# A change to a kernel

A Trainium2 kernel in raw Bass. Each change is traced through the code before it is run; then its result is given, and at the end why.

## The inputs

From the reference program:

~~~python
D_MODEL = 1024
BATCH = 1
SEQ = 1024
DEPTH = 2
DEC_BATCH = 8
DEC_SEQ = 8
PAST_LEN = 1024
PAGE_SIZE = 128
N_EVEN = (DEPTH + 1) // 2
N_ODD = DEPTH // 2
H_A = 8
HD_A = 64
W_A = H_A * HD_A
H_B = 8
BW_B = 64
W_B = H_B * BW_B
CONV_B = 4
C_LRU = 8.0
H_C = 8
CW_C = 128
W_C = H_C * CW_C
CHUNK = 128
D_FF = 3 * D_MODEL
CONV_F = 3
Q_BLOCK = 128
EPS = 1e-6
D_IN_EVEN = 3 * W_A + 2 * W_B
kernel_name = "stickbreak_rglru_chunkmlp_convffn_step"
~~~

The reference program's inputs, by name, type and shape:

~~~text
x_prompt: float32 [1, 1024, 1024]
x_sample: float32 [8, 8, 1024]
cache_k: float32 [1, 80, 128, 8, 64]
cache_v: float32 [1, 80, 128, 8, 64]
state_lru_h: float32 [1, 8, 512]
state_lru_conv: float32 [1, 8, 3, 512]
state_ffn_conv: float32 [2, 8, 2, 3072]
page_table: int32 [8, 8]
g_mix: float32 [2, 1024]
g_ffn: float32 [2, 1024]
w_in_even: float32 [1, 1024, 2560]
g_q: float32 [1, 64]
g_k: float32 [1, 64]
sb_bias: float32 [1, 8]
w_conv_lru: float32 [1, 4, 512]
b_conv_lru: float32 [1, 512]
w_rgate: float32 [1, 8, 64, 64]
b_rgate: float32 [1, 8, 64]
w_igate: float32 [1, 8, 64, 64]
b_igate: float32 [1, 8, 64]
lru_lambda: float32 [1, 8, 64]
w_out_even: float32 [1, 1024, 1024]
w_in_odd: float32 [1, 1024, 2048]
g_v: float32 [1, 1024]
w_spatial: float32 [1, 8, 128, 128]
b_spatial: float32 [1, 8, 128]
w_out_odd: float32 [1, 1024, 1024]
w_gate: float32 [2, 1024, 3072]
w_up: float32 [2, 1024, 3072]
w_ffn_conv: float32 [2, 3, 3072]
b_ffn_conv: float32 [2, 3072]
w_down: float32 [2, 3072, 1024]
~~~

## The kernel

This version passes the check below. Parts that the changes do not touch are left out, as marked.

~~~python
from contextlib import ExitStack
import concourse.bass as bass
from concourse import mybir
F32 = mybir.dt.float32
F32R = mybir.dt.float32r
BF16 = mybir.dt.bfloat16
ACT = mybir.ActivationFunctionType
ALU = mybir.AluOpType
P = 128
D = 1024
KT = D // P
SEQ = 1024
NSEQ, SLEN = 8, 8
NS = NSEQ * SLEN
CH = 364
T = 3 * CH
USED = SEQ + NS
PAGE, PAGES = 128, 8
# ... lines 19 to 21 left out
EPS = 1e-6
MASKED = -1.0e30
class Order:
    def __init__(self, eng, sem):
        self.eng, self.sem, self.base, self.k = eng, sem, 0, 0
        self.last = None
    def did(self, inst):
        inst.then_inc(self.sem, 1)
        self.k += 1
        self.last = (self.sem, self.base + self.k)
    def raises(self, inst, sem, value):
        inst.then_inc(sem, 1)
        self.last = (sem, value)
    def after(self):
        self.eng.wait_ge(*self.last)
# ... lines 37 to 42 left out
class Weights:
    def __init__(self, nc, ctx):
        self.raw = ctx.enter_context(nc.sbuf_tensor("w_raw", [P, 2, D], F32))
        self.hi = ctx.enter_context(nc.sbuf_tensor("w_hi_part", [P, 2, D], F32R))
        self.lo = ctx.enter_context(nc.sbuf_tensor("w_lo_part", [P, 2, D], F32R))
# ... lines 48 to 50 left out
        self.s_hi = ctx.enter_context(nc.semaphore("slab_hi_ready"))
        self.s_lo = ctx.enter_context(nc.semaphore("slab_lo_ready"))
        self.used = ctx.enter_context(nc.semaphore("slab_used"))
    def load(self, sp, n, par, src):
        sp.wait_ge(self.s_lo, n + 1)
        dst = self.raw[:, par, :]
        if len(src.shape) == 3:
            dst = dst.rearrange("p (k m) -> p k m", k=src.shape[1])
        sp.dma_start(dst, src).then_inc(self.in1 if par else self.in0, 16)
# ... lines 60 to 64 left out
    def split_hi_at(self, act, n, half, raw, dst, free):
        act.wait_ge(self.in1 if raw else self.in0, 16 * (half + 1))
        act.wait_ge(*free)
        act.activation(dst, self.raw[:, raw, :], ACT.Copy).then_inc(self.s_hi, 1)
# ... lines 69 to 86 left out
def dense(pe, bank, pairs, x_ready=None):
    last = len(pairs) - 1
# ... lines 89 to 92 left out
        for step, (w, x) in enumerate(((w_hi, x_hi), (w_lo, x_hi), (w_hi, x_lo))):
# ... lines 94 to 100 left out
        def sb(name, shape, dt=F32):
            return ctx.enter_context(nc.sbuf_tensor(name, shape, dt))
        self.x = sb("x_residual", [P, KT, T])
        self.rb = sb("rms_scale", [P, T])
        self.ident = sb("identity", [P, P])
        self.ones = sb("all_ones", [P, P])
# ... lines 107 to 113 left out
        def sb(name, shape, dt=F32):
# ... lines 115 to 121 left out
        self.bias = sb("stick_bias", [P, 8])
# ... lines 123 to 135 left out
class Load:
    def __init__(self, core, xs, prow, crow, hrow, sm):
        self.core, self.xs, self.prow, self.crow, self.hrow, self.sm = core, xs, prow, crow, hrow, sm
# ... lines 139 to 160 left out
    def small_rows(self, pool):
# ... lines 162 to 176 left out
        pool.dma_start(self.core.bias[:, :], dr["sb_bias"].to_broadcast((P, 8))).then_inc(small_in, 16)
    def gpsimd(self, pool):
        core, w, const_ready, masks_ready = self.core, self.core.w, self.const_ready, self.masks_ready
        pool.sem_inc(w.s_lo, 2)
        pool.memset(core.ident[:, :], 0.0).then_inc(const_ready, 1)
        pool.memset(core.ones[:, :], 1.0).then_inc(const_ready, 1)
# ... lines 183 to 204 left out
        core, xs = self.core, self.xs
# ... lines 206 to 221 left out
        core = self.core
# ... lines 223 to 230 left out
    def copy_group(self, eng, copy, n, done):
# ... lines 232 to 234 left out
        copy(self.core.x[:, 4 * g:4 * g + 4, t * P:t * P + rows],
             self.core.ps[:, n % 6, :].rearrange("p (q c) -> p q c", q=4)[:, :, 0:rows]).then_inc(done, 1)
# ... lines 237 to 251 left out
    def exp_act(self, act):
        act.wait_ge(self.dve_step, 2)
        act.activation(self.sm[:, 2, :], self.sm[:, 1, :], ACT.Exp, scale=-1.0).then_inc(self.exp_ready, 1)
    def vector(self, dve):
        core = self.core
# ... lines 257 to 270 left out
        core, sm, exp_ready = self.core, self.sm, self.exp_ready
# ... lines 272 to 302 left out
class Norm:
    def __init__(self, core, ctx, tag, act_hi, act_lo, sums, squares, gain):
        self.core, self.hi, self.lo, self.sums, self.sq, self.gain = core, act_hi, act_lo, sums, squares, gain
# ... lines 306 to 309 left out
    def split_act(self, act, before):
        for k in range(KT):
            before(k)
            act.activation(self.hi[:, k, :], self.core.x[:, k, :], ACT.Copy,
                           scale=self.gain(k)).then_inc(self.s_hi, 1)
    def squares_act(self, act):
        for k in range(KT):
            if k >= 3:
                act.wait_ge(self.s_sum, k - 2)
            dst = self.sums[:, :] if k == 0 else self.sq[k % 2]
            act.activation(dst, self.core.x[:, k, :], ACT.Square).then_inc(self.s_sq, 1)
# ... lines 321 to 331 left out
    def sums_pe(self, pe):
        pe.wait_ge(self.s_sum, KT - 1)
        for c in range(3):
            if c == 2:
                pe.wait_ge(self.s_root, 1)
            pe.matmul(self.core.ps[:, 6 + c % 2, 0:CH], self.core.ones[:, :], self.sums[:, c * CH:(c + 1) * CH],
                      start=True, stop=True).then_inc(self.s_mm, 1)
    def roots_act(self, act, first):
        act.preload_act_table_set("natural_log_exp_and_others")
        first(act)
        for c in range(3):
            act.wait_ge(self.s_mm, c + 1)
            act.activation(self.core.rb[:, c * CH:(c + 1) * CH], self.core.ps[:, 6 + c % 2, 0:CH], ACT.Ln,
                           scale=1.0 / D, bias=EPS).then_inc(self.s_root, 1)
        act.wait_ge(self.s_root, 3)
        act.activation(self.core.rb[:, :], self.core.rb[:, :], ACT.Exp, scale=-0.5).then_inc(self.s_rb, 1)
# ... lines 348 to 353 left out
SIDE = (
    (("x", 0), ("split", "q"), ("root", -1), ("gelu", -1)),
    (("x", 1), ("scan", -1)),
    (("x", 2), ("q", 0), ("out", -1)),
    (("q", 1), ("split", "k"), ("conv", 0)),
    (("q", 2), ("conv", 1), ("square", "q")),
    (("k", 0), ("split", "v"), ("qs", 0), ("qs", 1), ("qs", 2), ("k", 1), ("scale", "q")),
    (("k", 2), ("norm", "q"), ("r", 0), ("i", 0), ("square", "k")),
    (("v", 0), ("split", "g"), ("r", 1), ("i", 1), ("r", 2), ("i", 2)),
    (("v", 1), ("vt", 0), ("ks", 0), ("ks", 1), ("ks", 2), ("scale", "k"), ("decay", 0)),
    (("g", 0), ("vt", 1), ("norm", "k"), ("gain", 0)),
    (("v", 2), ("g", 1), ("kt", 0), ("kt", 1)),
    (("g", 2), ("split", "x"), ("vt", 2), ("kt", 2)),
)
LANES = 3
def side_items(step):
    for slot, items in enumerate(SIDE):
        for kind, which in items:
            group = step + 1
            if kind in ("root", "gelu", "scan", "out"):
                group = step
            if kind == "split":
                if which == "x":
                    group += 1
                if group > 4 or (group == 4 and which not in "xq") or (group == 0 and which in "xq"):
# ... lines 379 to 385 stand in the diff
    units = []
    for pair in range(4):
        for qb in range(8):
            n = (qb + 1) * P
            if n <= 512:
                units.append((pair, qb, 0, n, True, True, True))
            else:
                units.append((pair, qb, 512, n - 512, True, True, False))
                units.append((pair, qb, 0, 512, False, False, True))
    return units
def cached_items(slot):
    u, part = (slot - 1) // 3, (slot - 1) % 3
    if not 0 <= u < 4:
        return []
    keys = [[("K", 2 * u + a, 2 * c + h) for c in range(4) for h in range(2)] for a in range(2)]
    done = u > 0
# ... lines 402 to 409 stand in the diff
    per = len(units) // 4
    u = per * step + slot
    first = [("L", u, 0), ("L", u, 1)] if 0 <= u < len(units) else []
    turned = [("T", u - 1, 0), ("T", u - 1, 1)] if u > 0 else []
    opened = [("O", u - 1, 0)] if u > 0 and units[u - 1][5] else []
    items = [(kind, which, group) for s, kind, which, group in side_items(step) if s == slot]
    if step < 3 or slot == 0:
        return first + turned + items + opened
    items = cached_items(slot)
    return first + items[0:4] + turned + items[4:] + opened
class BankTable:
    def __init__(self, units):
        self.bank, self.before, self.at, self.emptied, self.edges = {}, {}, {}, {}, []
        last, count = {}, dict(lane=0, ring=0, tail=0, dve=0, act=0, filled=0, closed=0)
        edges = 0
        for u in units:
            edges += 2 * (not u[4])
            self.edges.append(edges)
        order = [(step, key) for step in range(-1, 4) for slot in slots_of(step)
                 for key in slot_order(step, slot, units)]
        order += [(3, ("W", 3, h)) for h in range(3)]
        for step, key in order:
            kind, n, h = key
# ... lines 433 to 447 stand in the diff
                    continue
                for half in range(2):
                    self.bank["Z", n // 2, half] = 3 + half
                    self.before["Z", n // 2, half] = last.get(3 + half)
                    last[3 + half] = ("Z", n // 2, half)
                    self.emptied["Z", n // 2, half] = (("kept_s", n + 2), ("taken_s", n + 2))
                continue
            else:
                continue
            self.bank[key], self.before[key] = bank, last.get(bank)
            last[bank] = key
# ... lines 459 to 461 left out
            if kind == "L":
                self.emptied[key] = (("kept", 2 * n + h + 1), ("taken", 2 * n + h + 1))
            elif kind == "O":
# ... lines 465 to 471 left out
            elif kind != "N":
                count["act"] += 2 if kind in ("vt", "kt") and n == 2 else 1
                self.emptied[key] = (("act", count["act"]),)
def phase_even(core, mix, k_sample, spill):
    core.phase = "_even"
# ... lines 477 to 480 left out
    KEYS, NEW = PAGES * PAGE, PAGES * PAGE + SLEN
    with ExitStack() as ctx:
        def sb(name, shape, dt=F32):
            return ctx.enter_context(nc.sbuf_tensor(name, shape, dt))
# ... lines 485 to 492 left out
        keep = [[keep_all[:, 512 * (2 * s + h):512 * (2 * s + h + 1)] for h in range(2)] for s in range(2)]
        take_all = sb("take_then_weights", [P, 4, 512])
        take = [[take_all[:, 2 * s + h, :] for h in range(2)] for s in range(2)]
# ... lines 496 to 504 left out
        nbias = sb("minus_stick_bias", [P, 8])
# ... lines 506 to 508 left out
        wtr_s = spare[:, 0, 0:PAGES * P].rearrange("p (g r) -> p g r", g=PAGES)
        keep_s, take_s = xb[:, 0:NEW], flat(vtok[0][:, :, :])[:, 0:NEW]
        qd = nb[:, 0:4 * NSEQ * 32].rearrange("p (c s r) -> p c s r", c=4, s=NSEQ)
        table = sb("page_table", [1, NSEQ * PAGES], mybir.dt.int64)
# ... lines 513 to 522 left out
        with ExitStack() as rows:
            def row_buffer(name, shape):
                return rows.enter_context(nc.sbuf_tensor(name, shape, F32))
# ... lines 526 to 530 left out
        vp = sb("v_pages", [P, 2, PAGES, 512])
# ... lines 532 to 543 left out
        kept, taken, scanned, edged, weighted, pv_done, o_out = (sem(n) for n in (
            "kept", "taken", "scanned", "edged", "weighted", "pv_done", "o_out"))
# ... lines 546 to 556 left out
        emptied_by = dict(dve=read_dve, act=read_act, kept=kept, taken=taken, o_out=o_out, st_ready=st_ready,
# ... lines 558 to 561 left out
        def bank(key, a, b, rows=P):
            return core.ps[0:rows, banks.bank[key], a:b]
        def lane(key):
            a, b = CUT[key[1]]
            return bank(key, 0, b - a)
        def wait_filled(eng, key):
            eng.wait_ge(filled, banks.at[key])
# ... lines 569 to 574 left out
        def _(sp):
# ... lines 576 to 602 left out
            def store_keys(j, chunks):
                cols = slice(j * P, (j + 1) * P)
                for c in chunks:
                    wait_emptied(sp, ("kt", c, j))
                    slot = (3 * j + c) % 2
                    if c < 2:
                        sp.dma_start(k_rows[:, 3 * c:3 * c + 3, cols], kst[:, slot, :, :]).then_inc(k_out[slot], 16)
                    else:
                        sp.dma_start(k_rows[:, 6:8, cols], kst[:, slot, 0:2, :]).then_inc(k_out[slot], 16)
                        sp.dma_start(k_new[:, cols], kst[0:NS, slot, 2, :]).then_inc(k_out[slot], 16)
# ... lines 613 to 617 left out
            for j in range(4):
                for kind in "kvg":
                    slab(kind, j)
                if j == 0:
                    sp.dma_start(table[:, :], dr["page_table"].rearrange("(o s) p -> o (s p)", o=1)).then_inc(tab_in, 16)
                    for r in range(16):
                        head = 2 * (r // 4) + r % 2
                        sp.dma_start(row_bias[8 * r:8 * r + 8, 0:1],
                                     dr["sb_bias"][:, head:head + 1].to_broadcast((8, 1))).then_inc(bias_in, 16)
                    sp.wait_ge(made, 6)
                    for r in range(1, 16):
                        sp.dma_start(cst[8 * r:8 * r + 8, :], cst[0:8, :]).then_inc(cst_in, 16)
                    for c in range(1, 4):
                        sp.dma_start(own[32 * c:32 * c + 32, :, :], own[0:32, :, :]).then_inc(own_in, 16)
                slab("x", j + 1)
                slab("q", j + 1)
                if j < 3:
                    gates(j + 1)
                store_keys(j, range(3 if j < 3 else 2))
# ... lines 637 to 646 stand in the diff
                    s = 2 * u + half
                    if u:
# ... lines 649 to 657 stand in the diff
                for a in range(2):
                    s = 2 * u + a
                    if u:
                        sp.wait_ge(pv_s, s - 1)
                    for pg in range(PAGES):
                        sp.dma_start(vp[:, a, pg, :],
                                     v_cache[bass.ds(number.pop((s, pg)), 1)].rearrange("o t c -> (o t) c")
                                     ).then_inc(v_in[a], 16)
                if u == 0:
# ... lines 667 to 672 stand in the diff
            key_pages(0, 1)
            for u in range(4):
                if u < 3:
                    key_pages(u + 1, 0)
                value_pages(u)
                if u < 3:
                    key_pages(u + 1, 1)
            sp.wait_ge(st_ready, 1)
# ... lines 681 to 693 left out
        def in_order(step, slot):
            return slot_order(step, slot, units)
        @block.tensor
        def _(pe):
# ... lines 698 to 700 left out
            def project(key, middle=None):
# ... lines 702 to 708 left out
                for k in range(KT):
# ... lines 710 to 712 left out
                    for s, (wt, xt) in enumerate(((w.hi, act_hi), (w.lo, act_hi), (w.hi, act_lo))):
                        mm = pe.matmul(bank(key, 0, b - a), wt[:, n % 2, col], xt[:, k, a:b], start=k == 0 and s == 0,
                                       stop=k == KT - 1 and s == 2)
                mm.then_inc(filled, 1)
            def first_slab():
                w.wait_ready(pe, 0)
                for k in range(KT):
                    pe.wait_ge(norm.s_lo, k + 1)
                    col = slice(k * P, (k + 1) * P)
                    for s, (wt, xt) in enumerate(((w.hi, act_hi), (w.lo, act_hi), (w.hi, act_lo))):
                        for c, (a, b) in enumerate(CUT_USED):
                            mm = pe.matmul(bank(("x", c, 0), 0, b - a), wt[:, 0, col], xt[:, k, a:b],
# ... lines 725 to 741 left out
            def rows(key):
# ... lines 743 to 748 left out
                for q, (t, m) in enumerate(tiles_of(c)):
                    src = vt[:, q * P:q * P + m] if kind == "vt" else kt[group % 2][:, t * P:t * P + m]
                    mm = pe.transpose(bank(key, q * P, (q + 1) * P, m), src, core.ident[:, :])
                mm.then_inc(filled, 1)
            def logits(u):
                pair, qb, lo, n, diagonal, _, _ = units[u]
                if u % PER == 0:
                    pe.wait_ge(normed, 2 * pair + 2)
                for h in range(2):
                    b = h * HD
                    key = ("L", u, h)
                    free(key)
                    mm = pe.matmul(bank(key, 0, n), mix[b:b + HD, pair, qb * P:(qb + 1) * P],
                                   kt[pair % 2][b:b + HD, lo:lo + n], start=True, stop=not diagonal,
                                   skip_group_check=True)
                    if not diagonal:
                        mm.then_inc(filled, 1)
                if diagonal:
                    for h in range(2):
                        pe.matmul(bank(("L", u, h), n - P, n), core.ident16[:, :], core.unseen[:, :], start=False,
                                  stop=True, skip_group_check=True).then_inc(filled, 1)
            def weights(u):
                n = units[u][3]
                for h in range(2):
# ... lines 773 to 777 left out
                    for q in range(n // P):
                        mm = pe.transpose(bank(key, q * P, (q + 1) * P), take[u % 2][h][:, q * P:(q + 1) * P],
# ... lines 780 to 782 left out
            def values(u):
                pair, qb, lo, n, _, opens, closes = units[u]
                if u % PER == 0:
                    wait_emptied(pe, ("vt", 2, pair))
# ... lines 787 to 815 left out
            def cached_logits(s):
                u, a = s // 2, s % 2
                wait_emptied(pe, ("K", s, 6))
                wait_emptied(pe, ("K", s, 7))
                pe.wait_ge(qd_ready, 5)
                for h in range(2):
                    if a == 0:
                        free(("Z", u, h))
# ... lines 824 to 828 left out
            def new_logits():
                free(("N", 0, 0))
# ... lines 831 to 833 left out
                pe.matmul(new, core.ident[:, :], cst[:, 0:8].unsqueeze(1).to_broadcast((P, 4, 8)),
# ... lines 835 to 841 left out
            def cached_weights(u, part):
                key = ("W", u, part)
                free(key)
                pe.wait_ge(w_ready, u + 1)
                if part == 2:
                    mm = pe.transpose(bank(key, 0, P, SLEN), take_s[:, KEYS:NEW], core.ident[:, :])
                else:
                    for g in range(4):
                        pg = 4 * part + g
                        mm = pe.transpose(bank(key, g * P, (g + 1) * P), take_s[:, pg * P:(pg + 1) * P],
                                          core.ident[:, :])
                mm.then_inc(filled, 1)
            def cached_values(u):
# ... lines 855 to 858 left out
                wait_emptied(pe, ("W", u, 2))
                for a in range(2):
                    pe.wait_ge(v_in[a], 128 * (u + 1))
                    pe.wait_ge(vn_in[a], 16 * (u + 1))
                    for pg in range(PAGES):
                        for c in range(4):
                            pe.matmul(core.ps[32 * c:32 * c + 32, 7, a * P:(a + 1) * P],
                                      wtr_s[:, pg, 32 * c:32 * c + 32], vp[:, a, pg, c * P:(c + 1) * P],
                                      start=pg == 0, stop=False, skip_group_check=True)
# ... lines 868 to 880 left out
            for step in range(-1, 4):
                for slot in slots_of(step):
                    u = PER * step + slot
                    pending = u > 0 and step < 3
                    for key in in_order(step, slot):
                        kind, which, part = key
                        if kind == "L" and part == 0:
                            logits(which)
                        elif kind == "T" and part == 0 and step == 3:
                            weights(which)
                        elif kind in SLABS:
                            if (kind, part) == ("x", 0):
                                continue
# ... lines 894 to 905 left out
                        elif kind == "N":
                            new_logits()
                        elif kind == "K":
                            cached_keys(which, part)
                        elif kind == "Z":
                            cached_logits(which)
                        elif kind == "W":
                            cached_weights(which, part)
                        elif kind == "V":
                            cached_values(which)
                        elif kind == "F":
                            cached_finish(which)
                    if u > 0:
                        values(u - 1)
            for part in range(3):
                cached_weights(3, part)
            cached_values(3)
            cached_finish(3)
        @block.scalar
        def _(act):
            intake.scalar(act)
            norm.split_act(act, lambda k: intake.columns_ready(act, k))
# ... lines 928 to 934 stand in the diff
                if u >= 2:
                    wait_filled(act, ("T", u - 2, 1))
# ... lines 937 to 949 stand in the diff
                if u:
                    act.wait_ge(pv_done, u)
                act.copy(wtr[:, 0, 0:n], bank(("T", u, 0), 0, n)).then_inc(read_act, 1)
            def split(which, group):
                n = slab_number(which, group)
                before = n - 2
                w.split_hi(act, n, n // 2, n % 2, (filled, banks.at[SLABS[before % GROUP], 2, before // GROUP]))
            def rows(key):
                kind, c, group = key
                wait_filled(act, key)
                src = bank(key, 0, 3 * P).rearrange("p (t c) -> p t c", c=P)
                if kind == "vt":
                    dst = vtok[group % 2][:, 3 * c:3 * c + 3, :]
# ... lines 963 to 965 left out
                else:
                    dst = kst[:, (3 * group + c) % 2, :, :]
                    if 3 * group + c >= 2:
                        act.wait_ge(*k_out_before(group, c))
                if c < 2:
                    act.copy(dst, src).then_inc(read_act, 1)
                else:
                    act.copy(dst[:, 0:2, :], src[:, 0:2, :]).then_inc(read_act, 1)
                    act.copy(dst[0:NS, 2, :], src[0:NS, 2, :]).then_inc(read_act, 1)
            def cached_keys(s, part):
                wait_filled(act, ("K", s, part))
# ... lines 977 to 980 left out
                act.copy(ktr[:, part // 2, 0:512], bank(("K", s, part), 0, 512)).then_inc(read_act, 1)
            def cached_sigmoids(u):
                z = core.ps[:, 3:5, :]
                if u:
                    wait_filled(act, ("W", u - 1, 2))
# ... lines 986 to 990 left out
                act.activation(keep_s[:, KEYS:NEW], zn[:, u, :], ACT.Sigmoid, scale=-0.125, bias=row_bias[:, 1:2]
                               ).then_inc(kept_s, 1)
                act.activation(take_s[:, KEYS:NEW], zn[:, u, :], ACT.Sigmoid, scale=0.125, bias=row_bias[:, 0:1]
                               ).then_inc(taken_s, 1)
                act.wait_ge(qk_done, 2 * u + 2)
                act.activation(keep_s[:, 0:KEYS].rearrange("p (h k) -> p h k", h=2), z, ACT.Sigmoid,
                               scale=-0.125, bias=row_bias[:, 1:2]).then_inc(kept_s, 1)
                act.activation(take_s[:, 0:KEYS].rearrange("p (h k) -> p h k", h=2), z, ACT.Sigmoid,
                               scale=0.125, bias=row_bias[:, 0:1]).then_inc(taken_s, 1)
            def cached_weights(u, part):
                key = ("W", u, part)
# ... lines 1002 to 1004 left out
                if part == 2:
                    act.copy(wtn, bank(key, 0, P, SLEN)).then_inc(read_act, 1)
                else:
                    act.copy(wtr_s[:, 4 * part:4 * part + 4, :].rearrange("p g r -> p (g r)"), bank(key, 0, 512)
                             ).then_inc(read_act, 1)
            def side(key):
                kind, which, group = key
                if kind == "split":
                    split(which, group)
                elif kind in ("r", "i"):
                    a, b = CUT[which]
                    wait_filled(act, key)
                    if group and which == 0 and kind == "r":
                        act.wait_ge(h_ready, group)
                    col = 52 if kind == "r" else 56
                    act.activation((rt if kind == "r" else it)[:, a:b], lane(key), ACT.Sigmoid,
                                   bias=core.par[:, col + group:col + group + 1]).then_inc(read_act, 1)
                elif kind == "square":
                    src = mix[:, group, :] if which == "q" else kt[group % 2]
                    wait_emptied(act, (which, 2, group))
                    if which == "k":
# ... lines 1026 to 1029 left out
                elif kind in ("qs", "ks"):
                    a, b = CUT[which]
                    wait_filled(act, key)
                    act.activation(nb[:, a:b], lane(key), ACT.Ln, scale=1.0 / HD, bias=EPS).then_inc(read_act, 1)
                elif kind == "scale":
                    wait_emptied(act, (which + "s", 2, group))
                    act.activation(nb[:, :], nb[:, :], ACT.Exp, scale=-0.5).then_inc(scale_ready, 1)
                elif kind == "decay":
                    wait_emptied(act, ("i", 2, group))
                    act.activation(at, rt, ACT.Exp, scale=core.gate_par[:, group, 2:3]).then_inc(decay_ready, 1)
                    act.wait_ge(decay_ready, group + 1)
                    act.activation(rt, rt, ACT.Tanh, scale=core.gate_par[:, group, 3:4]).then_inc(tanh_ready, 1)
                elif kind == "root":
# ... lines 1043 to 1050 left out
                elif kind == "P":
# ... lines 1052 to 1054 left out
                    act.copy(st, bank(key, 0, 512, 36)).then_inc(st_ready, 1)
                elif kind == "N":
                    act.wait_ge(new_done, 1)
                    act.copy(zn[:, :, :].rearrange("p u t -> p (u t)"), core.ps[:, 7, 0:32]).then_inc(new_read, 1)
                elif kind == "K" and group % 2 == 0:
                    cached_keys(which, group)
                elif kind == "W":
                    cached_weights(which, group)
                elif kind == "sigmoid":
                    cached_sigmoids(which)
            for step in range(-1, 4):
                for slot in slots_of(step):
# ... lines 1067 to 1073 stand in the diff
                        else:
                            side(key)
            for part in range(3):
                cached_weights(3, part)
        @block.gpsimd
        def _(pool):
            intake.gpsimd(pool)
            pool.memset(bd[:, :, :], 0.0).then_inc(bd_zero, 1)
# ... lines 1082 to 1094 left out
            def weights(u):
                _, _, _, n, diagonal, _, _ = units[u]
                for h in range(2):
                    k, t = keep[u % 2][h], take[u % 2][h]
                    pool.wait_ge(scanned, 2 * u + h + 1)
                    pool.wait_ge(taken, 2 * u + h + 1)
                    if not diagonal:
                        pool.tensor_tensor(t[:, n - 1:n], t[:, n - 1:n], keep[(u - 1) % 2][h][:, 0:1], ALU.mult
                                           ).then_inc(edged, 1)
                    pool.tensor_tensor(t[:, 0:n - 1], t[:, 0:n - 1], k[:, 1:n], ALU.mult).then_inc(weighted, 1)
            for step in range(-1, 4):
                for slot in slots_of(step):
                    for kind, which, part in in_order(step, slot):
                        if kind == "L" and part == 0:
                            weights(which)
                        elif kind == "split":
                            n = slab_number(which, part)
                            w.split_lo(pool, n, n % 2)
        @block.vector
        def _(dve):
            o = Order(dve, dve_step)
            intake.vector(dve)
            norm.split_dve(dve)
            norm.sums_dve(dve)
            intake.softplus(dve)
            o.did(dve.memset(xb[:, 0:3], 0.0))
# ... lines 1121 to 1136 stand in the diff
                if u:
                    dve.wait_ge(pv_done, u)
                dve.tensor_copy(wtr[:, 1, 0:n], bank(("T", u, 1), 0, n)).then_inc(read_dve, 1)
            opened = {}
            def output(u):
                pair, qb, _, _, _, opens, closes = units[u]
                if opens:
                    opened[pair, qb] = ("O", u, 0)
                if closes:
                    dve.wait_ge(pv_done, u + 1)
                    dve.tensor_copy(mix[:, pair, qb * P:(qb + 1) * P], bank(opened[pair, qb], 0, P)
                                    ).then_inc(o_out, 1)
            def evacuate(key):
                kind, c, group = key
                a, b = CUT[c]
                dst = dict(x=xb[:, 3 + a:3 + b], q=mix[:, group, a:b], k=kt[group % 2][:, a:b], v=vt[:, 0:b - a],
# ... lines 1153 to 1161 left out
                dve.tensor_tensor(dst, lane(key), core.rb[:, a:b], ALU.mult).then_inc(read_dve, 1)
            def conv(part, i):
                def tap(j):
                    return core.par[:, i + 36 + 4 * j:i + 37 + 4 * j]
                bias = core.par[:, i + 32:i + 33]
                xcs = xc[:, SEQ:SEQ + NS].rearrange("p (s t) -> p s t", t=SLEN)
                if part == 0:
# ... lines 1169 to 1171 left out
                    o.did(dve.tensor_scalar(xc[:, :], xb[:, 3:3 + T], tap(3), bias, ALU.mult, ALU.add))
# ... lines 1173 to 1182 left out
                o.did(dve.tensor_scalar(xcs, xs[:, :, 3:3 + SLEN], tap(3), bias, ALU.mult, ALU.add))
                for j in (2, 1, 0):
                    o.after()
                    step = dve.scalar_tensor_tensor(xcs, xs[:, :, j:j + SLEN], tap(j), xcs, ALU.mult, ALU.add)
# ... lines 1187 to 1236 left out
            def cached_keys(s, part):
                wait_filled(dve, ("K", s, part))
# ... lines 1239 to 1242 left out
                dve.tensor_copy(ktr[:, part // 2, 512:1024], bank(("K", s, part), 0, 512)).then_inc(read_dve, 1)
            def cached_after(u):
                dve.wait_ge(kept_s, 2 * u + 2)
                row = keep_s[:, ::-1]
                dve.tensor_tensor_scan(row, row, core.ones[:, 0:1].to_broadcast((P, NEW)), 1.0, ALU.mult, ALU.mult
# ... lines 1248 to 1252 left out
            def cached_masked(u):
# ... lines 1254 to 1256 left out
                dve.tensor_tensor(om.rearrange("p a (h d) -> p (a h) d", h=2),
                                  core.ps[:, 7, 0:2 * P].rearrange("p (b d) -> p b d", b=4),
                                  own[:, :, :].rearrange("p a h -> p (a h)").unsqueeze(2).to_broadcast((P, 4, HD)),
# ... lines 1260 to 1267 left out
            def side(key):
                kind, which, group = key
                if kind in SLABS:
                    evacuate(key)
                elif kind == "conv":
                    conv(which, group)
                elif kind == "norm":
                    r = "qk".index(which)
# ... lines 1276 to 1284 left out
                elif kind == "scan":
# ... lines 1286 to 1291 left out
                elif kind == "K" and group % 2:
                    cached_keys(which, group)
                elif kind == "V":
                    cached_masked(which)
                elif kind == "F":
                    cached_store(which)
                elif kind == "sigmoid":
                    cached_after(which)
            for step in range(-1, 4):
                for slot in slots_of(step):
                    u = PER * step + slot
                    if u > 1:
# ... lines 1304 to 1319 stand in the diff
            cached_store(3)
    core.slabs += 4 * GROUP
    w.skew += 4 * GROUP
class Lead:
    def __init__(self, core, tag, hi, lo, sq, gain, ready):
        self.core, self.hi, self.lo, self.sq, self.gain, self.ready = core, hi, lo, sq, gain, ready
        def sem(name):
            return core.sem(name + tag)
        self.s_hi, self.s_lo, self.s_sq = sem("xn_hi"), sem("xn_lo"), sem("squares")
        self.s_sum, self.s_mm, self.s_root, self.s_rb = sem("sq_sums"), sem("sum_mm"), sem("roots"), sem("rb_ready")
    def tile_act(self, act, m):
        x = self.core.x[:, m, :]
        act.wait_ge(*self.ready(m))
        act.activation(self.hi[:, m, :], x, ACT.Copy, scale=self.gain(m)).then_inc(self.s_hi, 1)
# ... lines 1334 to 1349 left out
    def sums_pe(self, pe):
        pe.wait_ge(self.s_sum, KT - 1)
        for c in range(3):
            if c == 2:
                pe.wait_ge(self.s_root, 1)
            pe.matmul(self.core.ps[:, 6 + c % 2, 0:CH], self.core.ones[:, :], self.core.rb[:, c * CH:(c + 1) * CH],
                      start=True, stop=True).then_inc(self.s_mm, 1)
    def roots_act(self, act):
        act.preload_act_table_set("natural_log_exp_and_others")
        for c in range(3):
            act.wait_ge(self.s_mm, c + 1)
            act.activation(self.core.rb[:, c * CH:(c + 1) * CH], self.core.ps[:, 6 + c % 2, 0:CH], ACT.Ln,
                           scale=1.0 / D, bias=EPS).then_inc(self.s_root, 1)
        act.wait_ge(self.s_root, 3)
        act.activation(self.core.rb[:, :], self.core.rb[:, :], ACT.Exp, scale=-0.5).then_inc(self.s_rb, 1)
# ... lines 1365 to 1368 left out
        self.core, self.layer, self.par, self.state, self.rows_free = core, layer, par, state, rows_free
# ... lines 1370 to 1395 left out
class Output:
    def __init__(self, core, tag, src, hi, lo, weight, next_slabs, gain, lead_hi, lead_lo, sq, params):
        self.core, self.tag, self.src, self.hi, self.lo = core, tag, src, hi, lo
# ... lines 1399 to 1405 left out
    def bank(self, m):
        return (self.core.bank_a, self.core.bank_b)[m % 2]
# ... lines 1408 to 1448 left out
    def vector(self, dve):
        for m in range(KT):
            dve.wait_ge(self.core.w.used, self.n0 + m + 3 - self.skew)
            tile = chunks(self.core.x[:, m, :])
            dve.tensor_tensor(tile, tile, self.bank(m)[:, :, 0:CH], ALU.add).then_inc(self.evac, 1)
            self.lead.tile_dve(dve, m)
class Ffn:
    TURNS = FT // 2
    def __init__(self, core, layer, hi, lo, buf, before, params, next_slabs):
        self.core, self.layer, self.hi, self.lo, self.buf, self.before = core, layer, hi, lo, buf, before
# ... lines 1459 to 1475 left out
    def turns(self, eng, body, order=None, per=0):
# ... lines 1477 to 1537 left out
    def tensor(self, pe, behind_down=None):
        core, w, n0, b = self.core, self.core.w, self.n0, self.buf
        def gu(n, slot, x_ready=None):
# ... lines 1541 to 1547 left out
        def down_step(m, k, done=None):
            bank = self.down_bank(m, True)
# ... lines 1550 to 1569 left out
        def body(i, last):
# ... lines 1571 to 1574 left out
            w.wait_ready(pe, n + 6 - last)
# ... lines 1576 to 1597 left out
    def scalar(self, act):
# ... lines 1599 to 1601 left out
        def split(n, half, slot, raw, j):
# ... lines 1603 to 1641 left out
    def vector(self, dve, behind_residual):
        core, n0, b, par = self.core, self.n0, self.buf, self.params.par
# ... lines 1644 to 1690 left out
        def body(i, last):
# ... lines 1692 to 1696 left out
            def residual(m):
                dve.wait_ge(self.down_done, 8 * i + 9 + m)
                tile = chunks(core.x[:, m, :])
                dve.tensor_tensor(tile, tile, self.down_bank(m, last)[:, :, 0:CH], ALU.add).then_inc(self.evac, 1)
# ... lines 1701 to 1711 left out
        self.core, self.ffn, self.ys, self.ysample = core, ffn, ys, ysample
# ... lines 1713 to 1766 left out
class Odd:
    def __init__(self, core, hi, lo, buf, ffn, lead):
        self.core, self.hi, self.lo, self.buf, self.ffn, self.lead = core, hi, lo, buf, ffn, lead
# ... lines 1770 to 1785 left out
    def sync(self, sp, next_slabs):
        w, dr, b, n0 = self.core.w, self.core.dram, self.buf, self.n0
        w_odd, w_s = dr["w_in_odd"][0], dr["w_spatial"][0]
        sp.dma_start(b.bs[:, :, :].rearrange("p h t -> p (h t)"), dr["b_spatial"].rearrange("o h t -> o (h t)")
                     .to_broadcast((P, 8 * P))).then_inc(self.w_in, 16)
# ... lines 1791 to 1904 left out
    def scalar(self, act, out):
        w, n0, b, ps = self.core.w, self.n0, self.buf, self.core.ps
        def split(h, is_u):
# ... lines 1908 to 1926 left out
        def scale(h):
            act.wait_ge(self.summed, h + 1)
            act.activation(b.ss[:, :], b.ss[:, :], ACT.Ln, scale=1.0 / P, bias=EPS).then_inc(self.logged, 1)
            act.wait_ge(self.logged, h + 1)
            act.activation(b.ss[:, :], b.ss[:, :], ACT.Exp, scale=-0.5).then_inc(self.scaled, 1)
# ... lines 1932 to 1963 left out
    def vector(self, dve, out):
        b, ps, rb = self.buf, self.core.ps, self.core.rb
        def evacuate(h, is_u):
            for c in range(3):
# ... lines 1968 to 1971 left out
                dst = b.ub[h % 2] if is_u else b.vb
# ... lines 1973 to 1989 left out
        def combine(h):
            dve.wait_ge(self.u_gelu, h + 1)
            for i in range(3):
                if i < 2:
                    dst = b.uv[:, h, i * 512:(i + 1) * 512].rearrange("p (n t) -> p n t", t=P)
                    u = b.ub[h % 2][:, i * 512:(i + 1) * 512].rearrange("p (n t) -> p n t", t=P)
                    src = ps[:, 5 + i, :].rearrange("p (n t) -> p n t", t=P)
                    bias = b.bs[:, h, :].unsqueeze(1).to_broadcast((P, 4, P))
                    dve.wait_ge(self.mix_done, 2 * h + i + 1)
                else:
                    dst = b.uv[:, h, SEQ:SEQ + NS].rearrange("p (n t) -> p n t", t=SLEN)
                    u = b.ub[h % 2][:, SEQ:SEQ + NS].rearrange("p (n t) -> p n t", t=SLEN)
                    src = ps[:, 7, 256:256 + NS].rearrange("p (n t) -> p n t", t=SLEN)
                    bias = b.bs[:, h, 0:SLEN].unsqueeze(1).to_broadcast((P, NSEQ, SLEN))
                    dve.wait_ge(self.sample_done, h + 1)
                dve.tensor_tensor(dst, src, bias, ALU.add).then_inc(self.added, 1)
                dve.wait_ge(self.added, 3 * h + i + 1)
                dve.tensor_tensor(dst, dst, u, ALU.mult).then_inc(self.mixed, 1)
# ... lines 2008 to 2036 left out
def phase_rest(core, mix, spill):
    core.phase = ""
    nc, dr = core.nc, core.dram
    w_odd, w_odd_out = dr["w_in_odd"][0], dr["w_out_odd"][0]
    def tensors(stack, names, shape, dt=F32):
# ... lines 2042 to 2100 left out
    with ExitStack() as ctx:
        block = ctx.enter_context(nc.Block())
        @block.sync
        def _(sp):
# ... lines 2105 to 2113 left out
            for done, count in ((ffn0.stored, 128), (odd.tok_out, 256), (ffn1.stored, 128)):
                sp.wait_ge(done, count)
# ... lines 2116 to 2176 left out
def build(nc, dram):
    with ExitStack() as ctx:
        core = Core(nc, ctx, dram)
        spill = nc.dram_tensor("x_spill", (P, KT, T), F32, kind="Internal").ap()
        with ExitStack() as even:
            mix = even.enter_context(nc.sbuf_tensor("mixed_even", [P, KT, T], F32))
# ... lines 2183 to 2207 left out
        if a.dtype.kind in "iu":
# ... lines 2209 to 2211 left out
    for i, (name, shape) in enumerate(OUTS):
# ... lines 2213 to 2216 left out
~~~

## The check

Each version is built for the chip and then run in the instruction-level simulator with its race detector on. The run must end, and the outputs must be finite and agree with the reference within bounds. A version can fail by a data race, a semaphore race, a deadlock, NaN or inf, wrong values, a read of memory that it has not written, or a refusal by the build. The simulator fills memory that was never written with NaN and refuses most reads of bytes that still belong to an earlier tile.

## Change 1, to the kernel above

~~~diff
--- before.py
+++ after.py
@@ -379,7 +379,12 @@
                     continue
             elif not 0 <= group < 4:
                 continue
+            if step == 3 and (kind in ("root", "scan") or (kind == "split" and which == "q")):
+                continue
             yield slot if step < 3 else 0, kind, which, group
+    if step == 2:
+        yield 10, "root", -1, 3
+        yield 11, "scan", -1, 3
 def slab_number(kind, group):
     return GROUP * group + SLABS.index(kind)
 def attention_units():
@@ -402,8 +407,9 @@
     if part == 0:
         return keys[0] + [("W", u - 1, h) for h in range(3) if done] + [("Z", 2 * u, 0)]
     if part == 1:
-        return ([("V", u - 1, 0)] if done else [("P", 0, 0), ("N", 0, 0)]) + keys[1][0:4]
-    return keys[1][4:8] + [("Z", 2 * u + 1, 0)] + ([("F", u - 1, 0)] if done else []) + [("sigmoid", u, 0)]
+        return ([("V", u - 1, 0)] if done else [("N", 0, 0)]) + keys[1][0:4]
+    last = {0: [], 1: [("P", 0, 0)], 2: [], 3: [("split", "q", 4)]}[u]
+    return keys[1][4:8] + [("Z", 2 * u + 1, 0)] + ([("F", u - 1, 0)] if done else []) + [("sigmoid", u, 0)] + last
 def slots_of(step):
     return range(len(SIDE) + (step == 3))
 def slot_order(step, slot, units):
@@ -433,15 +439,15 @@
             if kind in ("x", "q", "k", "v", "g", "r", "i", "qs", "ks", "vt", "kt"):
                 bank = count["lane"] if count["lane"] < 2 * LANES else count["lane"] % LANES
                 count["lane"] += 1
-            elif kind in "LTKW" and step == 3:
+            elif kind in ("L", "T", "K", "W", "P") and step == 3:
                 bank = (0, 1, 2, 5)[count["tail"] % 4]
                 count["tail"] += 1
-            elif kind in "LTO" and step < 3:
+            elif kind in ("L", "T", "O") and step < 3:
                 bank = 3 + count["ring"] % 5
                 count["ring"] += 1
             elif kind == "O":
                 bank = 6
-            elif kind in "PN":
+            elif kind == "N":
                 bank = 7
             elif kind == "Z":
                 if n % 2:
@@ -637,10 +643,12 @@
                 if j < 3:
                     store_values(j)
             sp.wait_ge(tab_in, 16)
-            wait_filled(sp, ("g", 2, 3))
             k_cache, v_cache = (dr[name][0].rearrange("n t h d -> n t (h d)") for name in ("cache_k", "cache_v"))
             v_rows_new = dr["v_sample"][0].rearrange("s t h d -> s t (h d)")
             number = {}
+            def read_number(s, pg):
+                number[s, pg] = sp.value_load(table[:, bass.ds(s * PAGES + pg, 1)].bitcast(mybir.dt.int32)[0:1, 0:1],
+                                              min_val=0, max_val=k_cache.shape[0] - 1)
             def key_pages(u, half):
                 for h in range(2):
                     q = 2 * half + h
@@ -649,9 +657,8 @@
                         wait_filled(sp, ("K", s - 2, 6 + h))
                     for g in range(4):
                         pg = 4 * h + g
-                        number[s, pg] = sp.value_load(
-                            table[:, bass.ds(s * PAGES + pg, 1)].bitcast(mybir.dt.int32)[0:1, 0:1],
-                            min_val=0, max_val=k_cache.shape[0] - 1)
+                        if u:
+                            read_number(s, pg)
                         sp.dma_start(kp[:, q, g, :], k_cache[bass.ds(number[s, pg], 1)].rearrange("o t c -> (o t) c")
                                      ).then_inc(k_in[q], 16)
             def value_pages(u):
@@ -667,6 +674,10 @@
                     sp.wait_ge(v_out, 128)
                 for a in range(2):
                     sp.dma_start(vn[a], v_rows_new[2 * u + a]).then_inc(vn_in[a], 16)
+            for s in range(2):
+                for pg in range(PAGES):
+                    read_number(s, pg)
+            wait_filled(sp, ("g", 2, 3))
             key_pages(0, 0)
             store_keys(3, (2,))
             store_values(3)
@@ -928,7 +939,7 @@
             w.split_hi(act, 1, 0, 1)
             norm.squares_act(act)
             norm.roots_act(act, intake.exp_act)
-            def sigmoids(u):
+            def sigmoids(u, by_head):
                 pair, _, _, n, _, _, _ = units[u]
                 if u == 0:
                     act.wait_ge(bias_ready, 1)
@@ -937,13 +948,14 @@
                     act.wait_ge(scanned, 2 * u)
                     if not units[u - 1][4]:
                         act.wait_ge(edged, banks.edges[u - 1])
-                for dst, sign, done, bias in ((keep, -0.125, kept, nbias), (take, 0.125, taken, core.bias)):
-                    for h in range(2):
-                        key = ("L", u, h)
-                        if dst is keep:
-                            wait_filled(act, key)
-                        act.activation(dst[u % 2][h][:, 0:n], bank(key, 0, n), ACT.Sigmoid,
-                                       scale=sign, bias=bias[:, 2 * pair + h:2 * pair + h + 1]).then_inc(done, 1)
+                both = ((keep, -0.125, kept, nbias), (take, 0.125, taken, core.bias))
+                for h, (dst, sign, done, bias) in ([(h, k) for h in range(2) for k in both] if by_head else
+                                                   [(h, k) for k in both for h in range(2)]):
+                    key = ("L", u, h)
+                    if dst is keep:
+                        wait_filled(act, key)
+                    act.activation(dst[u % 2][h][:, 0:n], bank(key, 0, n), ACT.Sigmoid,
+                                   scale=sign, bias=bias[:, 2 * pair + h:2 * pair + h + 1]).then_inc(done, 1)
             def transposed(u):
                 n = units[u][3]
                 wait_filled(act, ("T", u, 0))
@@ -1067,7 +1079,7 @@
                     for key in in_order(step, slot):
                         if key[0] == "L":
                             if key[2] == 0:
-                                sigmoids(key[1])
+                                sigmoids(key[1], False)
                         elif key[0] == "T":
                             if key[2] == 0:
                                 transposed(key[1])
@@ -1121,16 +1133,15 @@
             dve.tensor_scalar(nbias[:, :], core.bias[:, :], -1.0, None, ALU.mult).then_inc(bias_ready, 1)
             norm.scale_dve(dve)
             dve.wait_ge(spilled, 128)
-            def scan(u):
+            def scan(u, h):
                 _, _, _, n, diagonal, _, _ = units[u]
-                for h in range(2):
-                    row = keep[u % 2][h][:, 0:n][:, ::-1]
-                    dve.wait_ge(kept, 2 * u + h + 1)
-                    if u >= 1:
-                        dve.wait_ge(scanned, 2 * u + h - 1)
-                    dve.tensor_tensor_scan(row, row, core.ones[:, 0:1].to_broadcast((P, n)),
-                                           1.0 if diagonal else keep[(u - 1) % 2][h][:, 0:1], ALU.mult, ALU.mult
-                                           ).then_inc(scanned, 1)
+                row = keep[u % 2][h][:, 0:n][:, ::-1]
+                dve.wait_ge(kept, 2 * u + h + 1)
+                if u >= 1:
+                    dve.wait_ge(scanned, 2 * u + h - 1)
+                dve.tensor_tensor_scan(row, row, core.ones[:, 0:1].to_broadcast((P, n)),
+                                       1.0 if diagonal else keep[(u - 1) % 2][h][:, 0:1], ALU.mult, ALU.mult
+                                       ).then_inc(scanned, 1)
             def transposed(u):
                 n = units[u][3]
                 wait_filled(dve, ("T", u, 1))
@@ -1304,16 +1315,20 @@
                         output(u - 2)
                     if (step, slot) == (2, 0):
                         selectors()
-                    for key in in_order(step, slot):
+                    order = in_order(step, slot)
+                    apart = step == 3 and slot > 0 and order[2][0] == order[3][0] == "K"
+                    for key in order:
                         if key[0] == "L":
-                            if key[2] == 0:
-                                scan(key[1])
+                            if key[2] == 0 or not apart:
+                                scan(key[1], key[2])
                         elif key[0] == "T":
                             if key[2] == 1:
                                 transposed(key[1])
                         else:
                             side(key)
-                    if (step, slot) == (3, 0):
+                        if apart and key == order[3]:
+                            scan(order[1][1], 1)
+                    if (step, slot) == (2, 11):
                         queries()
             output(NU - 1)
             cached_masked(3)
~~~

### Trace

1. Hunks in order.
 - `side_items`: at step 3 it drops root, scan and split q; at step 2 it adds root 3 at slot 10 and scan 3 at slot 11.
 - `cached_items`: P moves from u = 0 part 1 to u = 1 part 2; split q 4 goes to the end of u = 3 part 2.
 - `BankTable`: P joins the tail rotation (0, 1, 2, 5); substring tests become tuple tests; of P and N only N is still given bank 7.
 - SP: the first 16 page numbers are read before `wait_filled(sp, ("g", 2, 3))`; `number` is filled by `read_number`.
 - Scalar `sigmoids` gets `by_head`, called with False.
 - Vector `scan(u, h)` does one head; buffers `keep`, semaphores `kept`, `scanned`.
 - Vector loop: `apart` delays the second head's scan; `queries()` moves from the end of (3, 0) to the end of (2, 11), writing `qd` in `nb`.

2. Side items. At step 2 most kinds have group 3. `("decay", 0)` for group 3 is at slot 8 and `("gain", 0)` at slot 9; root 3 is at slot 10 and scan 3 at slot 11. At step 3 slot 0, gelu and out still come with group 3. So decay, gain, root, scan, out keep their order. The bodies of root and scan (lines 1043 to 1050 and 1286 to 1291) are left out, so their buffers cannot be checked further.

3. Split q 4. Split x 4 is yielded at (2, 11), since its group is step + 2 = 4. Split q 4 now follows at (3, 12). Both Scalar's `side` and Pool's loop act on the key from `in_order`, so hi and lo are both still made once. The SP load of slab q 4 waits on `s_lo` of an earlier slab, not of this one, so no cycle through SP is visible.

4. P's bank. PE, Scalar, Pool, Vector and `BankTable` use the same `slot_order`, so P takes its turn in the rotation with `before` set from `last.get(bank)`. P's Scalar copy increments `st_ready`, which appears in `emptied_by`. Could P's later place hang SP? `sp.wait_ge(st_ready, 1)` comes after all key and value pages; P is at slot 6. Page loads for later u wait on K fills and, for the value pages, on `pv_s`, and no printed line makes those wait for the store. N takes bank 7 with `before` now the last ring user of bank 7, which the table handles. The emptied entry of P itself lies in lines left out.

5. Page numbers. `sp.wait_ge(tab_in, 16)` precedes the reads of `table`. Sequences 0 and 1 (u = 0, 16 pages) are in `number` before `key_pages(0, 0)`; for u = 1 to 3 each entry is read just before its key load. `value_pages(u)` pops each entry once, after both halves of u have been read. This closes.

6. Scalar `sigmoids(u, False)`: the list is keep h0, keep h1, take h0, take h1, the former order. The unpacking `h, (dst, sign, done, bias)` matches. `kept` and `taken` count as before.

7. `scan(u, h)` for steps below 3: `apart` is False, so both L keys call it, h = 0 then h = 1, where formerly L0 did both. The waits `kept >= 2u+h+1` and `scanned >= 2u+h-1` are unchanged. L0 and L1 are adjacent in `first`, so the sequence is the same.

8. `apart` at step 3. `per` is 48 // 4 = 12: each pair has four single units (qb 0 to 3) and four double ones. At slot 1 the order is L(37,0), L(37,1), K, K, K, K, T, ... : `order[2]` and `order[3]` are K, so h = 0 is scanned at L0, L1 is skipped, and after `order[3]` comes `scan(order[1][1], 1)` = scan(37, 1). Correct. At slot 2 `order[2]` is N, so `apart` is False and both are done at the L keys. At slot 3 `keys[1][4:8]` gives four K, and `scan(39, 1)` follows the second.

9. Last trip: `slots_of(3)` is range(13), so slot 12 exists. There u = 48, `first` is empty because 48 < 48 is false. `cached_items(12)` has u = 3, part = 2, starting with `keys[1][4:8]` = K(7,4), K(7,5), K(7,6), K(7,7). The order is those four, then T(47,0), T(47,1), then Z and the rest. Is `apart` True? slot > 0, `order[2][0] == order[3][0] == "K"`: yes. After K(7,7) Vector then runs `scan(order[1][1], 1)`, where `order[1]` is K(7,5): this is scan(7, 1), a scan that no unit asks for.

10. What does scan(7, 1) do? Unit 7 is pair 0, qb 5, lo 0, n 512, not diagonal. Its waits are `kept >= 16` and `scanned >= 14`, both long past. It reads and rewrites `keep[1][1][:, 0:512]` and reads `keep[0][1][:, 0:1]`, then raises `scanned` to 97. Unit 47 (pair 3, qb 7, lo 0, n 512) uses the same buffer, 47 % 2 = 1, h = 1.

11. Who else touches `keep[1][1]` then? Pool's `weights(47)` reads `k[:, 1:n]` with h = 1, that is columns 1 to 511, after `scanned >= 96` and `taken >= 96`. Is that read ordered before Vector's stray write? Vector's slot 12 begins with `output(46)`, and unit 46 (qb 7, upper half) does not close, so it makes no `pv_done` wait. Then come K(7,5) and K(7,7), each with `wait_filled`. PE issues K(7,4) to K(7,7) before T(47,0), and its wait on `weighted` for unit 47 belongs to `weights(47)` at T, later in its queue. At slot 11 PE ends with `values(46)`, which needs only unit 46's weights. So no printed chain leads from Pool's unit 47 read to the write.

12. Could the omitted waits of Vector's `cached_keys` supply the chain? Those guard `ktr`, whose users are the cached logits of earlier sequences, with Z(6) at slot 10; none of them consumes unit 47's weights. The first consumer of them is T47, behind K(7,7) on PE. The engines are independent processors tied only by semaphores (the Trainium skill, "Trainium Architecture — The Big Picture"), so Vector's program order says nothing about Pool. The race stays open.

13. Does the extra increment itself matter? `scanned` is raised by Vector alone, and number 97 follows number 96; Pool's highest wait is 96. No printed wait is met early by it. No hang results, as the stray scan's waits are satisfied.

14. `queries()` earlier: at (2, 11) norm q 3 (slot 6), and scale k and norm k 3 (slots 8, 9) are done with `nb` on Vector's queue. Step 3 has no qs or ks (group 4). Whether root, gelu or out use `nb` lies in lines left out; nothing printed shows a conflict.

15. Weighing: the one fault the printed lines show is the stray scan(7, 1) at slot 12, produced on every build. It rewrites `keep[1][1]` while Pool's `weights(47)` may still read it, with nothing between them. The build has no reason to refuse a legal repeat scan. If Pool happened to finish first, the values would survive, but the unordered pair remains for the race detector. The forecast is a data race on `keep[1][1]` between Vector and Pool.

Verdict before the run: it fails with a data race (chance of passing: 6 in 100).

### Result

The version failed with a data race.

~~~text
RaceCondition: Single-core race (core 0)
WRITE(x_residual) without proper synchronization with prior op READ(x_residual) which is Pool instruction #186, but this WRITE is only synchronized with Pool instructions through #182.
Prior Instruction I-6765 :  PL TensorTensor out=[dt.float32@take_then_weights_set+1536:[[2048, 128], [1, 511]]] in=[dt.float32@take_then_weights_set+1536:[[2048, 128], [1, 511]], dt.float32@x_residual_set+8089:[[8736, 128], [1, 511]]] op=AluOpType.mult  update:S[weighted_even]++1
Current Instruction I-7862 : DVE TensorScalarPtr wait:S[scanned_even]>=14 out=[dt.float32@x_residual_set+8599:[[8736, 128], [-1, 512]]] in=[dt.float32@x_residual_set+8599:[[8736, 128], [-1, 512]], dt.float32@x_residual_set+7064:[[8736, 128], [1, 1]], dt.float32@all_ones_set:[[128, 128], [0, 512]]] op0=AluOpType.mult reverse0=False op1=AluOpType.mult reverse1=False apply_transpose=False is_tensor_scalar_addr=False is_scalar_tensor_tensor=True is_tensor_tensor_scan=True negate_second_output=False  update:S[scanned_even]++1
~~~

## Trying a fix

Steps 9 to 11 found it: `wait:S[scanned_even]>=14` is scan(7, 1), whose write covers columns 8088 to 8599, `keep[1][1]`; Pool #186, `weights(47)`, reads 8089 to 8599, and Vector is synchronized only through #182. `apart` must also require an L key first.

~~~diff
--- before.py
+++ after.py
@@ -1317,5 +1317,5 @@
                         selectors()
                     order = in_order(step, slot)
-                    apart = step == 3 and slot > 0 and order[2][0] == order[3][0] == "K"
+                    apart = step == 3 and slot > 0 and order[0][0] == "L" and order[2][0] == order[3][0] == "K"
                     for key in order:
                         if key[0] == "L":
~~~

At slot 12 the order begins with K, so `apart` is False and scan(7, 1) disappears. At slots 1 to 11 the order begins with two L keys, so every delayed scan stays and `scanned` ends at 96. The patch adds no wait or buffer. The remaining risk is a fault hidden until now in the moved root, scan or `queries()`, whose bodies are left out, or in the split placed last. Chance of passing: 85 in 100.

The patched version passed the check.

The run confirms that the guard ends the fault; the patched version was not run on a chip. It cures: the scan that no unit asks for is gone, no order is added, and the delay of the second head stays where L keys lead and two K keys follow. The moves of P, root, scan and `queries()` passed only together, so no one hunk is proven. `by_head` stays False.

## Why change 1 failed

The rule is in the message: a write must be synchronized with an earlier read of the same bytes on another engine.

Before the change, both heads were scanned only at an `L` key, with that key's own unit, so a slot without `L` keys could start no scan.

A chip could compute wrong values: the Trainium skill's "Trainium Architecture — The Big Picture" says that engines run in parallel and synchronize only through semaphores, so Pool could multiply by overwritten factors.

The trace in hindsight. Steps 9 to 11 decided it, and their indices recount.

Step 14 is false where it says "scale k and norm k 3 (slots 8, 9) are done with `nb` on Vector's queue": scale k is `act.activation(nb[:, :], nb[:, :], ACT.Exp, scale=-0.5)`, a Scalar instruction.

Step 11's place for PE's `weighted` wait and step 12's reading of the `ktr` guards rest on left-out lines. The message settles that doubt, since it shows the write not ordered after the read. Steps 2 and 14 also lean on left-out bodies; the patched version keeps those edits and passed. The trace named no second fault, and the run showed none.

To carry over. When a change picks list entries by position and tests only some of them, run by hand any slot, such as an extra last one, where the leading entries may be missing and another kind of key takes their place.
